# A change to a kernel

A Trainium2 kernel in raw Bass. Each change is traced through the code before it is run; then its result is given, and at the end why.

## The inputs

From the reference program:

~~~python
D_MODEL = 1024
BATCH = 1
SEQ = 512
DEPTH = 1
DEC_BATCH = 8
DEC_SEQ = 4
PAST_LEN = 4096
PAGE_SIZE = 128
S5_WIDTH = D_MODEL // 2
S5_GROUP = 16
S5_GROUPS = S5_WIDTH // S5_GROUP
S5_STATE = 64
MLA_HEADS = 8
QK_NOPE = 64
QK_ROPE = 32
V_DIM = 64
Q_LORA = 384
KV_LORA = 256
ROPE_BASE = 10000.0
Q_BLOCK = 128
D_FF = 2816
NORM_EPS = 1e-6
IN_WIDTH = S5_WIDTH + Q_LORA + KV_LORA + QK_ROPE + 2 * D_MODEL
SPLITS = (S5_WIDTH, S5_WIDTH + Q_LORA, S5_WIDTH + Q_LORA + KV_LORA,
          S5_WIDTH + Q_LORA + KV_LORA + QK_ROPE, S5_WIDTH + Q_LORA + KV_LORA + QK_ROPE + D_MODEL)
kernel_name = "hybrid_s5_mla_macaron_step"
~~~

The reference program's inputs, by name, type and shape:

~~~text
x_prompt: float32 [1, 512, 1024]
x_sample: float32 [8, 4, 1024]
cache_latent: float32 [1, 320, 128, 256]
cache_k_rope: float32 [1, 320, 128, 32]
state_ssm_re: float32 [1, 8, 32, 64]
state_ssm_im: float32 [1, 8, 32, 64]
page_table: int32 [8, 32]
g_ffn1: float32 [1, 1024]
w_ffn1_gate: float32 [1, 1024, 2816]
w_ffn1_up: float32 [1, 1024, 2816]
w_ffn1_down: float32 [1, 2816, 1024]
g_mix: float32 [1, 1024]
w_in: float32 [1, 1024, 3232]
s5_a_re: float32 [1, 32, 64]
s5_a_im: float32 [1, 32, 64]
s5_log_dt: float32 [1, 32]
s5_b_re: float32 [1, 32, 64, 16]
s5_b_im: float32 [1, 32, 64, 16]
s5_c_re: float32 [1, 32, 16, 64]
s5_c_im: float32 [1, 32, 16, 64]
s5_d: float32 [1, 32, 16]
w_glu: float32 [1, 512, 512]
b_glu: float32 [1, 512]
w_a_out: float32 [1, 512, 1024]
g_q: float32 [1, 384]
w_uq: float32 [1, 384, 8, 96]
g_kv: float32 [1, 256]
w_uk: float32 [1, 256, 8, 64]
w_uv: float32 [1, 256, 8, 64]
w_b_out: float32 [1, 512, 1024]
w_out: float32 [1, 1024, 1024]
g_ffn2: float32 [1, 1024]
w_ffn2_gate: float32 [1, 1024, 2816]
w_ffn2_up: float32 [1, 1024, 2816]
w_ffn2_down: float32 [1, 2816, 1024]
g_final: float32 [1024]
~~~

## The kernel

This version passes the check below. Parts that the changes do not touch are left out, as marked.

~~~python
import math
import numpy as np
import concourse.bass as bass
from concourse import mybir
FP = mybir.dt.float32
FR = mybir.dt.float32r
U32 = mybir.dt.uint32
I32 = mybir.dt.int32
ALU = mybir.AluOpType
ACT = mybir.ActivationFunctionType
AX = mybir.AxisListType
P = 128
# ... lines 13 to 16 left out
KC = D_MODEL // P
D_FF = 2816
BLOCKS = (6, 6, 6, 4)
NB = len(BLOCKS)
HEAD = 2
NLAST = BLOCKS[-1]
# ... lines 23 to 30 left out
Q_LORA, KV_LORA = 384, 256
# ... lines 32 to 34 left out
GRP = 4
# ... lines 36 to 44 left out
NRAW = 4
# ... lines 46 to 49 left out
def build(nc, a):
# ... lines 51 to 100 left out
    RX, RT, RH = 2 * KC * T4, 8 * T4, 2 * max(BLOCKS) * T4
# ... lines 102 to 110 left out
    hid_hi = inside("hid_hi", [max(BLOCKS), TOK], FR, rh, 0, RH)
    hid_lo = inside("hid_lo", [max(BLOCKS), TOK], FR, rh, max(BLOCKS) * T4, RH)
# ... lines 113 to 129 left out
    wl_hi = inside("wl_hi", [KC, NLAST, P], FR, rx, 0, RX)
    wl_lo = inside("wl_lo", [KC, NLAST, P], FR, rx, 16384, RX)
    lh_hi = inside("lh_hi", [NLAST, TOK], FR, tail, 0, TAIL)
    lh_lo = inside("lh_lo", [NLAST, TOK], FR, tail, NLAST * T4, TAIL)
# ... lines 134 to 141 left out
    assert early >= 2 * NLAST * T4 and early >= 2 * H7 and early >= 8 * T4
# ... lines 143 to 195 left out
    s_new = inside("s_new", [DEC_BATCH * NEW], FP, rw, 4096, RW)
    pt_new = inside("pt_new", [DEC_BATCH * HT], FP, rw, 5120, RW)
    kr = [at("kr%d" % i, [UJ, PAGE], FP, raw_at + 8192 + 1024 * i) for i in range(4)]
    NKR = len(kr)
    p_n = at("p_n", [2, UJ * PAGE], FP, raw_at + 12288)
    pt_n = at("pt_n", [2, UJ * P], FP, raw_at + 14336)
    NKV = 3
    def kv_place(v, page):
        f = v * UNIT % RING
        if f + UNIT <= RING:
            return f + page
        return page if page < GRP else f + page - GRP
    v_p = inside("v_p", [4, H * VD], FP, rt, 0, RT)
    k_h = [inside("k_h0", [SEQ], FP, rt, 8192, RT), inside("k_h1", [SEQ], FP, rt, 10240, RT), inside("k_h2", [SEQ], FP, rw, 14720, RW)]
    w_uk = inside("w_uk", [LC, H * NOPE], FP, rt, 12288, RT)
    diag = inside("diag", [2, P], FP, rt, 16384, RT)
    w_uv = inside("w_uv", [LC, H * VD], FP, rw, 0, RW)
    p_p = inside("p_p", [2, SEQ], FP, rw, 0, RW)
    pt_p = inside("pt_p", [2, SEQ], FP, rw, 4096, RW)
    o_t = inside("o_t", [UC, TOK], FP, rh, 8 * T4, RH)
    NG = 3
    gate_m = inside("gate_m", [NG, TOK], FP, rw, 8192, RW)
    NA = NG + 2
    gate_a = inside("gate_a", [2, TOK], FP, rs, 2048, RS)
    gate_b = [inside("gate_b%d" % x, [KC // 2, TOK], FP, start, offset, size)
              for x, (start, offset, size) in enumerate(((rh, 8192, RH), (rx, 8 * T4, RX)))]
    z_hi = inside("z_hi", [UC, TOK], FR, rx, 0, RX)
    z_lo = inside("z_lo", [UC, TOK], FR, rx, 4 * T4, RX)
    g_hi = inside("g_hi", [UC, TOK], FR, rx, 8 * T4, RX)
    g_lo = inside("g_lo", [UC, TOK], FR, rx, 12 * T4, RX)
    a_part = inside("a_part", [KC, TOK], FP, rx, 0, RX)
    w_uv2 = inside("w_uv2", [LC, H * VD], FP, rh, 2048, RH)
    m_hi = inside("m_hi", [KC, TOK], FR, rs, 0, RS)
    o_hi = inside("o_hi", [UC, TOK], FR, rs, 8 * T4, RS)
    o_lo = inside("o_lo", [UC, TOK], FR, rs, 12 * T4, RS)
    m_lo = inside("m_lo", [KC, TOK], FR, rs, 16 * T4, RS)
    olat = inside("olat", [LC, H, NEW], FP, rs, 24 * T4, RS)
    comb = inside("comb", [256], FP, rs, 24 * T4 + 2048, RS)
    sel = inside("sel", [DEC_BATCH, HT], FP, rh, 2048 + 4096, RH)
    b_part = inside("b_part", [2, TOK], FP, rt, 4 * T4, RT)
    merged = inside("merged", [2, TOK], FP, rt, 6 * T4, RT)
    h_kept = nc.dram_tensor("h_kept", [P, KC, TOK], FP, kind="Internal").ap()
    gates = nc.dram_tensor("gates", [2 * KC, P, TOK], FP, kind="Internal").ap()
    e = nc.alloc_psum_tensor("e", [P, 4, 512], FP)
    d = nc.alloc_psum_tensor("d", [P, 2, 2, 512], FP)
    GU = [2 * n for n in BLOCKS]
    MIX = ("u0", "u1", "c0", "c1", "c2", "g0", "u2", "u3", "g1", "r", "v0", "g2", "v1", "g3")
    NGP = 4
    S_MIX = 2 * D_FF // P + NB * KC
    S_Q = S_MIX + len(MIX)
    S_G = S_Q + H // 2
    S_GLU = S_G + 2 * KC - NGP
    S_A = S_GLU + UC // 2
    S_B = S_A + KC // 2
    S_OUT = S_B + KC // 2
    S_FFN2 = S_OUT + KC
    T_Q = S_MIX + len(MIX)
    T_B = T_Q + H
# ... lines 254 to 266 stand in the diff
    ORDER = []
    for n in range(NU):
        ORDER += [("P1", n), ("P7", n)] + [("P3", n - 1)] * (n > 0) + [("P6", n), ("P2", n)] + [("P4", n - 1)] * (n > 0) + [("P5", n)]
    ORDER += [("P3", NU - 1), ("P4", NU - 1)]
    NP = len(ORDER)
    T_LAST = T_FFN2 + 2 * HEAD + NP
    AT = {x: k for k, x in enumerate(ORDER)}
    KIND = {"P1": 0, "P2": 1, "P3": 2, "P5": 3, "P6": 4, "P7": 5, "P4": 6}
    X_ORDER = (0, 5, 4, 3, 1, 2, 6)
    def tile_of(j):
        b = next(b for b in range(NB) if j < sum(BLOCKS[:b + 1]))
        j0, nb = sum(BLOCKS[:b]), BLOCKS[b]
        return j if b + 1 == NB else j0 + (j - j0) // 2 + nb // 2 * ((j - j0) % 2)
    HELD = {"A11": (0, 5), "X": (1, 6), "A12": (2, 7), "A22": (3, 9, 10), "Y": (4, 8)}
    FROM = {"P1": "A11", "P2": "A12", "P7": "X", "P6": "A11", "P3": "A12", "P4": "A22", "P5": "Y"}
    READ = {"A11": (0, 0), "A12": (0, 1), "A22": (1, 1), "X": (0, 0), "Y": (1, 0)}
    ADDED = {"X": (1, 0), "Y": (1, 1)}
    LAST_READ = {"A11": "P6", "A12": "P3", "X": "P7", "A22": "P4", "Y": "P5"}
    LAST_HELD = (("X", NU), ("A11", NU), ("A22", NU), ("Y", NU), ("X", NU + 1), ("A12", NU), ("A11", NU + 1), ("A22", NU + 1))
    def weight_block(n, row, half):
        kind, where = UNITS2[n]
        if kind == "g":
            return a["w_gu2"][2 * tile_of(where) + row][:, half * KC // 2 * P:(half + 1) * KC // 2 * P]
        b, i = where
        w = BLOCKS[0] // 2 * P
        src, c = (a["w_d2a"], half * w) if b == 0 else (a["w_d2b"], (2 * (b - 1) + half) * w)
        return src[2 * i + row][:, c:c + w]
    def held(n, x):
        return HELD[x][n % len(HELD[x])]
    def wide(n, x):
        return wr[held(n, x)][:, 0:steps(n), :]
    def landed(n, x):
        name, first = WR_IN[held(n, x)]
        return sem[name], first + 16 * (n // len(HELD[x]) + 1)
    def added(n, x):
        return sem["acc_%s%d" % (x.lower(), n % 2)], 16 * (n // 2 + 1)
    def dense(n):
        return UNITS2[n][0] == "d"
    def pair_of(n):
        return UNITS2[n][1]
    def steps(n):
        return BLOCKS[0] // 2 if dense(n) else KC // 2
    def read_last(n, x):
        sums = {"A11": [(S.s4_sum, n + 1)], "X": [(S.s2_sum, n + 1)]}
        return [after("w_lod", AT[LAST_READ[x], n] + 1)] + sums.get(x, [])
    def before(n, x):
        return n - len(HELD[x])
    def before_unit(n, kind):
        return sum(1 for m in range(n) if UNITS2[m][0] == kind)
    def bank(n, x):
        i = 3 * (n % 2) + x
        return e[:, i, 0:HALF] if i < 3 else d[:, (i - 3) // 2, (i - 3) % 2, 0:HALF]
    def hidden_steps(q):
        if q == 0:
            return AT["P7", 2], AT["P3", 1], AT["P2", 2], AT["P4", 1]
        n = UNIT_OF["g", 2 * q + 1]
        b = next(b for b in range(NB) if q < sum(BLOCKS[:b + 1]) // 2)
        if b and q == sum(BLOCKS[:b]) // 2:
# ... lines 325 to 345 stand in the diff
    JOBS = J_A + 2 * KC
    Y_BANK = (2, 2, 2, 0)
    def jobs(n):
        if n < 22:
            return [2 + n]
        if n < 23:
            return []
        if n < 27:
            return [J_GLU + 2 * (n - 23), J_GLU + 2 * (n - 23) + 1]
        if n < 28:
            return []
        if n < 4 * H:
            return [J_A + 2 * (n - 28), J_A + 2 * (n - 28) + 1]
        return list(range(J_POST, JOBS))
    J_POST = J_A + 8
    def new_bank(r, k):
        return d[:, 0, k, :] if r else e[:, k, :]
    def job_bank(k):
        return d[:, 0, 0, 0:HALF] if k >= J_POST and (k - J_POST) % 2 == 0 else e[:, 3, 0:HALF]
    def branch_place(r):
        return gate_a[:, r % NA, :] if r % NA < 2 else gate_m[:, r % NA - 2, :]
    def job_slot(k):
        if k < J_GLU:
            return S_G + k // 2
        return S_GLU + (k - J_GLU) // 4 if k < J_A else S_A + (k - J_A) // 4
    def ends_slot(k):
        return k + 1 == JOBS or job_slot(k + 1) != job_slot(k)
    def raw_pos(s):
        return s % 2 if S_G <= s < S_OUT else s % NRAW
    def raw_count(s):
        p = raw_pos(s)
        first = sum(1 for x in range(p, S_G, NRAW))
        two = sum(1 for x in range(S_G + p, S_OUT, 2)) if p < 2 else 0
        if s < S_G:
            return s // NRAW + 1
        if s < S_OUT:
            return first + (s - S_G) // 2 + 1
        return first + two + (s - S_OUT) // NRAW + 1
    def raw_before(s):
        if S_G + 2 <= s < S_OUT + 2:
            return s - 2
        if s == S_G or s == S_G + 1:
            return s - 2
        if s == S_OUT + 2 or s == S_OUT + 3:
            return S_G - 6 + (s - S_OUT)
        return s - NRAW
    def last_tile(s):
        if s < S_Q:
            return s
        if s < S_G:
            return T_Q + 2 * (s - S_Q) + 1
        if s < S_OUT:
            return T_B + 2 * (s - S_B) + 1
        return T_OUT + s - S_OUT
    def slot_chunks(s):
        if s < S_MIX:
            r = s
            for nb in BLOCKS:
                if r < 2 * nb:
# ... lines 405 to 441 left out
    LATER = {"slu": ("silu_done", sum(BLOCKS)), "mul": ("hid_done", sum(BLOCKS)), "h7h": ("hidh_done", sum(BLOCKS)), "h7l": ("hidl_done", sum(BLOCKS)),
             "w_hid": ("glu_act", UC), "w_lod": ("zg_done", UC), "pr": ("tile_done", T_FFN2 + 2 * HEAD),
             "xn_done": ("x_ready", 3 * KC), "xt_done": ("m_ready", KC), "x7h": ("xhi_done", 3 * KC), "x7l": ("cq_ready", QC),
             "c11": ("pp_scaled", 4 * H), "c12": ("exp_done", 4 * H), "c21": ("hj_evac", JOBS), "c22": ("un_o", UNITS), "hvt": ("q_done", H), "p1_out": ("k_done", H // 2)}
    sem.update({new_: sem[old] for new_, (old, first) in LATER.items()})
    def after(name, n):
        old, first = LATER[name]
        return sem[old], first + n
    WR_IN = ([("unit_in%d" % i, 16 * UNIT * len(range(i, UNITS, NKV))) for i in range(NKV)] +
# ... lines 451 to 456 left out
    def _(sp):
# ... lines 458 to 464 left out
        def slots(s0, src, count, n, first=0):
            assert s0 % NRAW == 0
            whole = count // NRAW
            if whole:
                with sp.Fori(0, whole) as i:
                    for r in range(NRAW):
                        sp.wait_ge(S.lo_done, s0 + r - NRAW + 1 + NRAW * i)
                        sp.dma_start(raw[:, r, 0:n, :], src[first + r + NRAW * i].rearrange("p (c n) -> p c n", n=P)
                                     ).then_inc(sem["raw_in%d" % r], 16)
            for r in range(whole * NRAW, count):
                slot(s0 + r, src[first + r], n)
        first = a["w_gu1"][0].rearrange("p (c n) -> p c n", n=P)
        load(gains[:, :], a["gains"], S.gains_in)
        load(raw[:, 0, 0:4, :], first[:, 0:4, :], S.raw_first)
        load(raw[:, 0, 4:8, :], first[:, 4:8, :], S.raw_in0)
# ... lines 480 to 492 left out
        def ffn_slots():
            s, g, c = 0, 0, 0
            for b, nb in enumerate(BLOCKS):
                k = NRAW if b == 0 else 0
                slots(s + k, a["w_gu1"], GU[b] - k, 8, first=g + k)
                s, g = s + GU[b], g + GU[b]
                down, o = (a["w_d1a"], 0) if b == 0 else (a["w_d1b"], c - BLOCKS[0])
# ... lines 500 to 632 left out
        for i in range(2 * HEAD):
# ... lines 634 to 639 left out
        for t, n, x in sorted((7 * n + when[x], n, x) for n in range(2, NU) for x in HELD):
            weight_load(n, x)
        for m in range(KC):
# ... lines 643 to 646 left out
            sp.dma_start(wr[i][:, 0:NLAST, :], a["w_d2b"][m, :, (BLOCKS[1] + BLOCKS[2]) * P:].rearrange("p (c n) -> p c n", n=P)
# ... lines 648 to 654 left out
    def _(act):
# ... lines 656 to 705 left out
        def ffn(norm, g_next, norm_next):
            s, t, f = 0, 0, 0
            for b, nb in enumerate(BLOCKS):
                def gate_up(i, last=False, first=False):
                    for r in range(4):
                        if r != 1 or not first:
                            split_hi(s + r + 2, t + r + 1 + 4 * i, i, nb if last and r >= 2 else 8)
                        if r == 0 and first:
# ... lines 714 to 722 left out
                gate_up(0, first=b == 0)
# ... lines 724 to 728 left out
                for m in range(KC):
# ... lines 730 to 734 left out
                    if b == NB - 1:
# ... lines 736 to 740 left out
        def part_hi(k):
            if k >= NP + KC:
                return
            if k >= NP:
                x, n = LAST_HELD[k - NP]
                act.wait_ge(*landed(n, x))
                act.wait_ge(*after("pr", L_FREE + 1))
                nc.scalar.copy(wl_hi[:, k - NP, :, :], wr[held(n, x)][:, 0:NLAST, :]).then_inc(S.w_hid, 1)
# ... lines 749 to 751 left out
            if typ == "P6":
                act.wait_ge(S.s2_sum, n + 1)
            elif typ == "P3":
# ... lines 755 to 763 left out
            nc.scalar.copy(ws_hi[k % NWS][:, 0:steps(n), :], wide(n, x)).then_inc(S.w_hid, 1)
        def x7_split_hi(i):
            x = X_ORDER[i]
            if x in (0, 1, 2):
                act.wait_ge(*after("xn_done", {0: 1, 2: 3, 1: 4}[x]))
            else:
                act.wait_ge(*after("xt_done", {5: 1, 3: 2, 4: 3, 6: 4}[x]))
            src = {0: xn[:, 0, :, :], 1: xn[:, 2, :, :], 2: xn[:, 3, :, :], 3: xn[:, 1, :, :], 4: xn[:, 0, :, :], 5: x_t1[:, :, :], 6: xn[:, 2, :, :]}[x]
            nc.scalar.copy(x7_hi[:, x, :, :], src).then_inc(S.x7h, 1)
        def hidden_hi(q):
            act.wait_ge(*after("hvt", q + 1))
            c = q % (BLOCKS[0] // 2)
            nc.scalar.copy(h7_hi[c][:, 0:3, :], hv[:, 0:3, :]).then_inc(S.h7h, 1)
            nc.scalar.copy(h7_hi[c][:, 3:7, :], hv[:, 3:7, :]).then_inc(S.h7h, 1)
        def last_hidden_hi(i):
            if i == NLAST - 1:
                act.wait_ge(*after("mul", sum(BLOCKS)))
            else:
                act.wait_ge(*after("mul", sum(BLOCKS) - NLAST + i + 1))
            nc.scalar.copy(halves(lh_hi[:, i, :]), hv[:, 1:3, :] if i % 2 else hv[:, 0:8:7, :]).then_inc(S.h7h, 1)
        def silu_first(n):
            act.wait_ge(*after("c11", n + 1))
            j = pair_of(n)
            nc.scalar.activation(sl[j % NSL][:, 0:HALF], sl[j % NSL][:, 0:HALF], ACT.Silu).then_inc(S.slu, 1)
        def ffn2():
            s, t = S_FFN2, T_FFN2
            def product_out(k):
                typ, n = ORDER[k]
                act.wait_ge(*after("pr", k + 1))
                if not dense(n):
                    j = pair_of(n)
                    if typ == "P1":
                        if j >= NSL:
                            act.wait_ge(*after("mul", j - NSL + 1))
                        nc.scalar.copy(sl[j % NSL][:, 0:HALF], bank(n, 0)).then_inc(S.p1_out, 1)
                    if typ == "P7":
                        nc.scalar.copy(upb[j % NSL][:, HALF:TOK], bank(n, 2)).then_inc(S.p7_out, 1)
                    if typ == "P6":
                        nc.scalar.copy(upb[j % NSL][:, 0:HALF], bank(n, 0)).then_inc(S.p6_out, 1)
                    if typ == "P3":
                        nc.scalar.activation(sl[j % NSL][:, HALF:TOK], bank(n, 0), ACT.Silu).then_inc(S.c12, 1)
            root(N_FFN2, 0, D_MODEL)
            split_hi(s + 2, t + 1, n=8)
            split_hi(s + 3, t + 2, n=8)
            x7_split_hi(0)
            act.wait_ge(S.evac, t + 1)
            nc.scalar.activation(sl[0][:, :], sl[0][:, :], ACT.Silu).then_inc(S.slu, 1)
            x7_split_hi(1)
            part_hi(4)
            part_hi(5)
            x7_split_hi(2)
            x7_split_hi(3)
            part_hi(6)
            part_hi(7)
            product_out(0)
            x7_split_hi(4)
            product_out(1)
            product_out(2)
            x7_split_hi(5)
# ... lines 823 to 831 stand in the diff
                    silu_first(n)
                if k in HI_AT:
                    hidden_hi(HI_AT[k])
                if k == L_FREE:
                    last_hidden_hi(0)
                    last_hidden_hi(1)
                if k == L_THIRD:
                    last_hidden_hi(2)
            nc.scalar.activation(stat[:, 0, 0:1], lane[:, 1:2], ACT.Sqrt)
            last_hidden_hi(3)
            last_down(E_LAST)
        X_PARTS = ((0, 1), (1, 2), (2, 4), (4, 6), (6, 8))
        for i, (c0, c1) in enumerate(X_PARTS):
            nc.scalar.dma_start(h[:, c0:c1, :], a["x"][:, c0:c1, :]).then_inc(sem["x_in%d" % i], 16)
        act.wait_ge(S.root_cell, 1)
        nc.scalar.activation(silu[:, 0, 0:1], silu[:, 0, 0:1], ACT.Sqrt)
        act.wait_ge(S.gains_in, 16)
        for k in range(KC):
            for i, (c0, c1) in enumerate(X_PARTS):
                if k == c0:
                    act.wait_ge(sem["x_in%d" % i], 16)
            scaled_hi(x_hi[:, k, :], h[:, k, :], G_FFN1 + k)
            if k == 0:
                act.wait_ge(S.raw_first, 16)
                nc.scalar.copy(w_hi[:, 0, 0:4, :], raw[:, 0, 0:4, :]).then_inc(S.hi_first, 1)
            if k == 2:
                act.wait_ge(S.raw_in0, 16)
                nc.scalar.copy(w_hi[:, 0, 4:8, :], raw[:, 0, 4:8, :]).then_inc(S.hi_done, 1)
        split_hi(1, None)
        for k in range(KC):
            square(N_FFN1, k, h[:, k, :])
        act.wait_ge(S.ones_in, 32)
        ffn(N_FFN1, G_MIX, N_MIX)
        def scan_out(c):
            act.wait_ge(S.y_pe, c + 1)
            b = Y_BANK[c]
            nc.scalar.copy(z[:, c, :].rearrange("p (k b s) -> p k b s", b=2, s=2),
                           e[:, b:b + 2, 0:HALF].rearrange("p b (s k) -> p k b s", s=2)).then_inc(S.y_out, 1)
        def gate_keep(g, t):
            act.wait_ge(S.evac, t + 1)
            nc.scalar.dma_start(gates[g], gbuf[:, g % 2, :]).then_inc(sem["gp_out%d" % (g % 2)], 16)
        def latent_square(norm, k, t, src):
            act.wait_ge(S.evac, t + 1)
            square(norm, k, src)
        for i, m in enumerate(MIX):
            t = S_MIX + i
            split_hi(t + 2, t + 1)
            if m == "u0":
                root(N_MIX, 0, D_MODEL)
                nc.scalar.activation(trigq[:, :], trig[:, :], ACT.Copy, scale=SCALE).then_inc(S.trig_done, 1)
            if m == "c0":
                latent_square(N_Q, 0, t, cq[:, 0, :])
            if m == "c1":
                latent_square(N_Q, 1, t, cq[:, 1, :])
            if m == "c2":
                latent_square(N_Q, 2, t, cq[:, 2, :])
            if m == "g0":
                gate_keep(0, t)
                root(N_Q, 0, Q_LORA)
# ... lines 891 to 1047 left out
    def _(pool):
# ... lines 1049 to 1072 left out
        def ffn():
            t, f = 0, 0
            for b, nb in enumerate(BLOCKS):
# ... lines 1076 to 1082 left out
                with pool.Fori(0, nb // 2 - (b == NB - 1)) as i:
                    for j in range(2):
                        chunk(j, i)
                if b == NB - 1:
# ... lines 1087 to 1096 left out
                if b == NB - 1:
# ... lines 1098 to 1102 left out
        def ffn2():
            for n, x in ((0, "Y"), (1, "X"), (1, "Y")):
                add_block(n, x)
            for n in range(-1, NU):
                if 2 <= n + 2 < NU:
                    add_block(n + 2, "X")
                if 2 <= n + 2 < NU:
# ... lines 1110 to 1123 left out
        def phase_table(first, end):
            w = first
# ... lines 1126 to 1211 left out
    def _(dve):
# ... lines 1213 to 1263 left out
        def ffn(norm, g_next, x_count):
            s, t, f = 0, 0, 0
            for b, nb in enumerate(BLOCKS):
                def gate_up(i, last=False, first=False):
                    for r in range(4):
                        split_lo(s + r + 2, i, nb if last and r >= 2 else 8)
                        if r == 0 and first:
                            inverse(norm, rstd)
                        dst = (gate, up)[r % 2][:, r // 2, :]
                        src = e[:, 2:4, 0:HALF] if first and r == 2 else d[:, r % 2, :, 0:HALF]
                        dve.wait_ge(S.tile_done, t + r + 1 + 4 * i)
                        nc.vector.tensor_tensor(halves(dst), src, halves(rstd[:, :]), ALU.mult).then_inc(S.evac, 1)
                gate_up(0, first=b == 0)
# ... lines 1277 to 1281 left out
                if b == NB - 1:
# ... lines 1283 to 1289 left out
                for m in range(KC):
# ... lines 1291 to 1294 left out
                    if b == NB - 1:
# ... lines 1296 to 1309 left out
        def part_lo(k):
# ... lines 1311 to 1313 left out
            if k >= NP + 6:
                dve.wait_ge(*after("mul", sum(BLOCKS) - 1))
            if k >= NP:
                nc.vector.tensor_tensor(wl_lo[:, k - NP, :, :], wr[held(*LAST_HELD[k - NP][::-1])][:, 0:NLAST, :], wl_hi[:, k - NP, :, :].bitcast(FP),
# ... lines 1318 to 1322 left out
            if typ == "P7":
                dve.wait_ge(*landed(n, "A22"))
                dve.wait_ge(*after("w_lod", AT["P1", n] + 1))
                nc.vector.tensor_tensor(wide(n, "A11"), wide(n, "X"), wide(n, "A22"), ALU.add).then_inc(S.s2_sum, 1)
            if typ == "P2":
# ... lines 1328 to 1330 left out
        def x7_split_lo(i):
            x = X_ORDER[i]
            dve.wait_ge(*after("x7h", i + 1))
            src = {0: xn[:, 0, :, :], 1: xn[:, 2, :, :], 2: xn[:, 3, :, :], 3: xn[:, 1, :, :], 4: xn[:, 0, :, :], 5: x_t1[:, :, :], 6: xn[:, 2, :, :]}[x]
            nc.vector.tensor_tensor(x7_lo[:, x, :, :], src, x7_hi[:, x, :, :].bitcast(FP), ALU.subtract).then_inc(S.x7l, 1)
# ... lines 1336 to 1343 left out
        def multiplied(j):
            dve.wait_ge(*after("slu", j + 1))
            if j >= HEAD:
                n = UNIT_OF["g", j]
                dve.wait_ge(*after("c12", n + 1))
                dve.wait_ge(*after("c21", n + 1))
                dve.wait_ge(*after("c22", n + 1))
            else:
                dve.wait_ge(S.evac, T_FFN2 + 2 * j + 2)
            q = j // 2
            if q >= 1:
                dve.wait_ge(*after("h7l", 2 * min(q, NQ)))
            if q > NQ:
                dve.wait_ge(*after("h7l", 2 * NQ + 1 + j % 2))
            nc.vector.tensor_tensor(hv[:, 1:3, :] if j % 2 else hv[:, 0:8:7, :], halves(sl[j % NSL][:, :]), halves(upb[j % NSL][:, :]),
                                    ALU.mult).then_inc(S.mul, 1)
# ... lines 1360 to 1365 left out
        def hidden_lo(q, i):
            c = q % (BLOCKS[0] // 2)
            r = (slice(0, 3), slice(3, 7))[i]
            dve.wait_ge(*after("h7h", 2 * q + i + 1))
            nc.vector.tensor_tensor(h7_lo[c][:, r, :], hv[:, r, :], h7_hi[c][:, r, :].bitcast(FP), ALU.subtract).then_inc(S.h7l, 1)
        def last_hidden_lo(i):
            dve.wait_ge(*after("h7h", 2 * NQ + i + 1))
            nc.vector.tensor_tensor(halves(lh_lo[:, i, :]), hv[:, 1:3, :] if i % 2 else hv[:, 0:8:7, :], halves(lh_hi[:, i, :]).bitcast(FP),
                                    ALU.subtract).then_inc(S.h7l, 1)
        def add_half(n, row, x, src, scale, done, *after):
            m = 2 * pair_of(n)[1] + row
            out = last_half(h[:, m, :], x)
            for w in after:
                dve.wait_ge(*w)
            nc.vector.scalar_tensor_tensor(out=out, in0=src, scalar=scale, in1=out, op0=ALU.mult, op1=ALU.add).then_inc(done, 1)
        def product_out(typ, n):
            if dense(n):
                if typ == "P1":
                    add_half(n, 0, 0, bank(n, 0), 0.5, S.p1_out)
                if typ == "P2":
                    add_half(n, 0, 0, bank(n, 1), 0.5, S.c11, after("p1_out", n + 1))
                if typ == "P7":
                    add_half(n, 1, 1, bank(n, 2), 0.5, S.p7_out)
                if typ == "P6":
                    add_half(n, 1, 0, bank(n, 0), -0.5, S.p6_out)
                if typ == "P5":
                    add_half(n, 1, 1, bank(n, 0), -0.5, S.c22, (S.p7_out, n + 1))
                if typ == "P3":
                    add_half(n, 0, 1, bank(n, 0), 0.5, S.c12)
                if typ == "P4":
                    add_half(n, 1, 0, bank(n, 2), 0.5, S.c21, (S.p6_out, n + 1))
                return
            j = pair_of(n)
            if typ == "P2":
                dve.wait_ge(*after("p1_out", n + 1))
                out = sl[j % NSL][:, 0:HALF]
                nc.vector.tensor_tensor(out, out, bank(n, 1), ALU.add).then_inc(S.c11, 1)
            if typ == "P5":
                dve.wait_ge(S.p7_out, n + 1)
                out = upb[j % NSL][:, HALF:TOK]
                nc.vector.tensor_tensor(out, out, bank(n, 0), ALU.subtract).then_inc(S.c22, 1)
            if typ == "P4":
                dve.wait_ge(S.p6_out, n + 1)
                out = upb[j % NSL][:, 0:HALF]
                nc.vector.tensor_tensor(out, bank(n, 2), out, ALU.subtract).then_inc(S.c21, 1)
        def ffn2():
            s, t = S_FFN2, T_FFN2
            def evacuate(r):
                dve.wait_ge(S.tile_done, t + r + 1)
                dst = (sl, upb)[r % 2][r // 2][:, :]
                nc.vector.tensor_tensor(halves(dst), dtile(t + r), halves(rstd[:, :]), ALU.mult).then_inc(S.evac, 1)
            dve.wait_ge(S.rms_done, N_FFN2 + 1)
            for x in range(2):
                ins = nc.vector.reciprocal(last_half(rstd[:, :], x), last_half(rms[:, :], x))
            link(ins)
            evacuate(0)
            split_lo(s + 2, n=8)
            x_scaled(0, 0)
            x_scaled(1, 1)
            split_lo(s + 3, n=8)
            evacuate(1)
            x_scaled(2, 3)
            x_sum(x_t1[:, :, :], xn[:, 1, :, :], xn[:, 3, :, :], ALU.subtract, 1)
            x_sum(xn[:, 1, :, :], xn[:, 0, :, :], xn[:, 1, :, :], ALU.subtract, 2)
            x7_split_lo(0)
            x_sum(xn[:, 0, :, :], x_t1[:, :, :], xn[:, 0, :, :], ALU.subtract, 3)
            x7_split_lo(1)
# ... lines 1433 to 1440 stand in the diff
            part_lo(6)
            x7_split_lo(5)
            for k in (3, 4):
# ... lines 1444 to 1449 stand in the diff
                    product_out(typ, n)
                part_lo(k + NWS)
                if k == 0:
                    x_sum(xn[:, 2, :, :], xn[:, 2, :, :], xn[:, 0, :, :], ALU.add, 4)
                if k == 2:
                    x7_split_lo(6)
                if k in SUMS_AT:
                    hidden_sums(SUMS_AT[k])
                if k in LO_A_AT:
                    hidden_lo(LO_A_AT[k], 0)
                if k in LO_B_AT:
                    hidden_lo(LO_B_AT[k], 1)
                for j in MULTIPLIED_AT.get(k, ()):
                    multiplied(j)
                if k == L_FREE:
                    last_hidden_lo(0)
                    last_hidden_lo(1)
                if k == L_THIRD:
                    last_hidden_lo(2)
            j = sum(BLOCKS) - 1
            dve.wait_ge(*after("c12", NU))
            dve.wait_ge(*after("c21", NU))
            nc.vector.tensor_tensor(hv[:, 1:3, :], halves(sl[j % NSL][:, :]), halves(upb[j % NSL][:, :]), ALU.mult).then_inc(S.mul, 1)
            last_hidden_lo(3)
            last_down(T_LAST)
        def p(x):
            return s5p[:, x, :]
        def tt(o, x, y, op):
            link(nc.vector.tensor_tensor(o, x, y, op))
        def complex_product(out, x, y, n):
            t0, t1, t2, t3 = (z_tmp[:, i, 0:n, :] for i in range(4))
            nc.vector.tensor_tensor(t0, x[0], y[0], ALU.mult)
            nc.vector.tensor_tensor(t1, x[1], y[1], ALU.mult)
            nc.vector.tensor_tensor(t2, x[0], y[1], ALU.mult)
            link(nc.vector.tensor_tensor(t3, x[1], y[0], ALU.mult))
            nc.vector.tensor_tensor(out[0], t0, t1, ALU.subtract)
            link(nc.vector.tensor_tensor(out[1], t2, t3, ALU.add))
        def s5_parameters(m):
            A = [apow[:, 1, x, :] for x in range(2)]
            if m == 0:
                dve.wait_ge(S.s5_act, 1)
                nc.vector.tensor_tensor(p(TH), p(AIM), p(DT), ALU.mult)
                link(nc.vector.tensor_tensor(p(TA), p(ARE), p(DT), ALU.mult))
                nc.vector.engine_nop().then_inc(S.s5_dve, 1)
                dve.wait_ge(S.pt_in, 32)
                nc.vector.tensor_scalar(pt_sb[0:1, :], pt_sb[0:1, :], 0, POOL - 1, ALU.max, ALU.min)
                nc.vector.tensor_scalar(gidx32[:, :], gidx[:, :], float(ROPE), lane[:, 0:1], ALU.mult, ALU.add).then_inc(S.idx_done, 1)
            if m == 1:
                link(nc.vector.tensor_scalar(p(NTURN), p(TH), 1.0 / (2 * math.pi), ROUND, ALU.mult, ALU.add))
                link(nc.vector.tensor_scalar(p(NTURN), p(NTURN), -ROUND, None, ALU.add))
                for c in TWO_PI:
                    link(nc.vector.scalar_tensor_tensor(out=p(TH), in0=p(NTURN), scalar=-c, in1=p(TH), op0=ALU.mult, op1=ALU.add))
                link(nc.vector.tensor_scalar(p(TH), p(TH), PI, -PI, ALU.min, ALU.max))
                nc.vector.engine_nop().then_inc(S.s5_dve, 1)
            if m == 2:
                dve.wait_ge(S.s5_act, 3)
                tt(p(COST), p(SHALF), p(SHALF), ALU.mult)
                link(nc.vector.tensor_scalar(p(COST), p(COST), -2.0, 1.0, ALU.mult, ALU.add))
                nc.vector.engine_nop().then_inc(S.s5_dve, 1)
# ... lines 1509 to 1794 left out
        def branch_low(first, end):
            for c in range(first, end):
# ... lines 1797 to 1900 left out
        merged_lo(KC - 1)
        dve.wait_ge(S.h_in, 16)
        for m in range(KC):
            t = T_OUT + m
            split_lo(S_OUT + m + 2, n=8)
            dve.wait_ge(S.tile_done, t + 1)
            nc.vector.tensor_tensor(halves(h[:, m, :]), dtile(t), halves(h[:, m, :]), ALU.add).then_inc(S.evac, 1)
            dve.wait_ge(S.xhi_done, 2 * KC + m + 1)
            pair = 2 * (m // (KC // 2))
            nc.vector.tensor_tensor(halves(x_lo[:, m, :]), xn[:, pair:pair + 2, m % (KC // 2), :], halves(x_hi[:, m, :]).bitcast(FP),
                                    ALU.subtract).then_inc(S.x_ready, 1)
            if m >= KC - 3:
                part_lo(m - KC + 3)
        part_lo(3)
        ffn2()
    @block.tensor
    def _(pe):
        mm = nc.tensor.matmul
        def products(par, pos, c0, nk, xh, xl, wait_x=None, value=0, ks=None, out=None):
            out = d[:, par, :, 0:HALF] if out is None else out
            for k in range(nk) if ks is None else ks:
                if wait_x is not None:
                    pe.wait_ge(wait_x, value + k + 1)
                for w, x in ((w_hi, xh), (w_hi, xl), (w_lo, xh)):
                    for b in range(2):
                        first = k == 0 and x is xh and w is w_hi
                        stop = k == nk - 1 and w is w_lo
                        ins = mm(out[:, b, :], w[:, pos, c0 + k, :], x[:, k, b * HALF:(b + 1) * HALF], start=first, stop=stop)
            return ins
        def tile(s, t, pos, c0, nk, xh, xl, i_s=0, i_t=0, free=True, **kw):
            pe.wait_ge(S.lo_done, s + 1 + i_s)
            if free:
                pe.wait_ge(S.evac, t - 1 + i_t)
            products(t % 2, pos, c0, nk, xh, xl, **kw).then_inc(S.tile_done, 1)
        def column_sums(norm, bank, before=None):
            if before is not None:
                pe.wait_ge(*before)
            pe.wait_ge(S.sum_done, SUM0[norm + 1] if norm < N_FIN else SUM0[N_FIN] + KC - 1)
            for b in range(2):
                ins = mm(e[:, bank + b, 0:HALF], ones[:, :], m_sum[:, b * HALF:(b + 1) * HALF], start=True, stop=True)
            ins.then_inc(S.ss_done, 1)
        def last_products(x, m, ks):
            for k in ks:
                for w, v in ((wl_hi, lh_hi), (wl_hi, lh_lo), (wl_lo, lh_hi)):
                    ins = mm(last_bank(x, m), w[:, m, k, :], last_half(v[:, k, :], x), start=k == 0 and v is lh_hi and w is wl_hi,
                             stop=k == NLAST - 1 and w is wl_lo)
            return ins
        def last_sums(x):
            pe.wait_ge(S.sum_done, SUM0[N_FIN] + (KC - 2) * (x + 1))
            pe.wait_ge(S.sq_done, SQ0[N_FIN] + KC * (x + 1))
            for i, o in enumerate(LAST):
                mm(e[:, 0, 3 * x + i:3 * x + i + 1], f_sum[:, x, o:o + P], ones[:, 0:1], start=True, stop=False)
                ins = mm(e[:, 0, 3 * x + i:3 * x + i + 1], f_sq[:, KC - 1, o:o + P], ones[:, 0:1], start=False, stop=True)
            ins.then_inc(S.ss_done, 1)
        def last_spread(x):
            for i in range(len(LAST)):
                o, w = (i * P, P) if i < 2 else (2 * P, HALF - 2 * P)
                pe.wait_ge(S.fin_diag, 3 * x + i + 1)
                ins = mm(e[:, 1 + x, o:o + w], ones[:, :], t_diag[:, x, o:o + w], start=True, stop=True)
# ... lines 1960 to 1966 stand in the diff
                    pe.wait_ge(*after("c21", NU - 1))
                if m == 5:
                    pe.wait_ge(*after("c11", NU))
                if m == 6:
                    pe.wait_ge(*after("c12", NU))
# ... lines 1972 to 1982 stand in the diff
            for m in range(KC):
                last_products(0, m, [nb - 1]).then_inc(S.tile_done, 1)
            for m in range(KC):
                pe.wait_ge(S.evac, t + LAST_FREE[m])
                last_products(1, m, range(nb)).then_inc(S.tile_done, 1)
                if m == 3:
                    last_sums(0)
                if m == 5:
                    last_spread(0)
            pe.wait_ge(S.evac, t + 2 * KC)
            last_sums(1)
            last_spread(1)
        def product(k):
            typ, n = ORDER[k]
            pe.wait_ge(*after("w_lod", k + 1))
            if n >= 2:
                older = n - 2
                if typ == "P1":
                    pe.wait_ge(*after("c12", older + 1))
                if typ == "P2":
                    pe.wait_ge(*after("c11", older + 1))
                if typ == "P7":
                    pe.wait_ge(*after("c21", older + 1))
            if typ == "P6":
                pe.wait_ge(*after("p1_out", n + 1))
            if typ == "P5":
                pe.wait_ge(S.p6_out, n + 1)
            if typ in ("P3", "P4"):
                pe.wait_ge(*after("c22", n + 1))
            if typ == "P4" and not dense(n):
                pe.wait_ge(S.p7_out, n + 1)
            x = KIND[typ]
            if dense(n):
                pe.wait_ge(*after("h7l", 2 * (BLOCKS[0] // 2) * (pair_of(n)[0] + 1)))
            elif n < 2:
                pe.wait_ge(*after("x7l", X_ORDER.index(x) + 1))
            out = bank(n, {"P2": 1, "P7": 2, "P4": 2}.get(typ, 0))
            for c in range(steps(n)):
                xh, xl = (h7_hi[c][:, x, :], h7_lo[c][:, x, :]) if dense(n) else (x7_hi[:, x, c, :], x7_lo[:, x, c, :])
                for w, v in ((ws_hi, xh), (ws_hi, xl), (ws_lo, xh)):
                    ins = mm(out, w[k % NWS][:, c, :], v, start=typ in ("P1", "P2", "P7") and c == 0 and w is ws_hi and v is xh,
                             stop=c == steps(n) - 1 and w is ws_lo, skip_group_check=typ in ("P6", "P5", "P3", "P4"))
            ins.then_inc(S.pr, 1)
        def ffn2(norm, x_count, before):
            s, t = S_FFN2, T_FFN2
            tile(s, t, 0, 0, KC, x_hi, x_lo, wait_x=S.x_ready, value=x_count)
            column_sums(norm, 0, before)
            for r in range(1, 2 * HEAD):
                tile(s + r, t + r, r % 2, 0, KC, x_hi, x_lo)
            pe.wait_ge(S.rms_done, norm + 1)
            for k in range(NP - 2):
                if ORDER[k] == ("P1", 1):
                    pe.wait_ge(S.evac, t + 2 * HEAD)
                product(k)
            last_down(E_LAST)
        def ffn(norm, x_count, before):
            s, t, f = 0, 0, 0
            for b, nb in enumerate(BLOCKS):
                wx = dict(wait_x=S.x_ready, value=x_count) if b == 0 else {}
                if t == 0:
                    pe.wait_ge(S.lo_first, 1)
                    products(0, 0, 0, KC, x_hi, x_lo, ks=range(4), **wx)
                    pe.wait_ge(S.lo_done, 1)
                    products(0, 0, 0, KC, x_hi, x_lo, ks=range(4, KC), **wx).then_inc(S.tile_done, 1)
# ... lines 2047 to 2062 left out
                for r, ks in ((0, range(nb - 1)), (1, range(nb // 2))):
                    pe.wait_ge(S.lo_done, s + r + 1)
                    pe.wait_ge(S.evac, t + r - 1)
                    products(r, r, 0, nb, hid_hi, hid_lo, ks=ks, **hid_in)
                products(0, 0, 0, nb, hid_hi, hid_lo, ks=[nb - 1], **hid_in).then_inc(S.tile_done, 1)
                products(1, 1, 0, nb, hid_hi, hid_lo, ks=range(nb // 2, nb)).then_inc(S.tile_done, 1)
# ... lines 2069 to 2258 left out
        def unit_scores(v):
# ... lines 2260 to 2264 left out
            for c in range(LC):
                for g in range(GRP):
                    first, second = kv_place(v, g), kv_place(v, GRP + g)
                    mm(e[32 * g:32 * g + 32, v % 2, 0:UJ * PAGE], qlat[:, c, b, :],
                       kv[:, first:second + 1:second - first, c * PAGE:(c + 1) * PAGE], start=c == 0, stop=False)
# ... lines 2270 to 2385 left out
def laid_out(i):
# ... lines 2387 to 2392 left out
    for n in (1, 2):
        g, u_, dn = (one["w_ffn%d_%s" % (n, w)] for w in ("gate", "up", "down"))
        out["w_gu%d" % n] = np.stack([chunks(g), chunks(u_)], 1).reshape(-1, P, D_MODEL)
        cut = BLOCKS[0] * P
# ... lines 2397 to 2403 left out
    first = np.concatenate([kr_w, w_in[:, lat:lat + KV_LORA], w_in[:, S5_WIDTH:lat], w_in[:, :S5_WIDTH]], 1)
    out["w_in"] = chunks(first)
# ... lines 2406 to 2478 left out
~~~

## The check

Each version is built for the chip and then run in the instruction-level simulator with its race detector on. The run must end, and the outputs must be finite and agree with the reference within bounds. A version can fail by a data race, a semaphore race, a deadlock, NaN or inf, wrong values, a read of memory that it has not written, or a refusal by the build. The simulator fills memory that was never written with NaN and refuses most reads of bytes that still belong to an earlier tile.

## Change 1, to the kernel above

~~~diff
--- before.py
+++ after.py
@@ -254,13 +254,13 @@
     T_OUT = T_B + KC
     T_FFN2 = T_OUT + KC
     E_LAST = T_FFN2 + 2 * HEAD
-    AHEAD = 3
+    AHEAD = (0, 3, 3, 2)
     UNITS2 = []
     for b, nb in enumerate(BLOCKS):
         j0 = sum(BLOCKS[:b])
-        UNITS2 += [("g", j) for j in range(j0, j0 + nb) if j >= HEAD and not (b and j < j0 + AHEAD)]
+        UNITS2 += [("g", j) for j in range(j0, j0 + nb) if j >= HEAD and j >= j0 + AHEAD[b]]
         if b + 1 < NB:
-            UNITS2 += [("g", j) for j in range(j0 + nb, j0 + nb + AHEAD)]
+            UNITS2 += [("g", j) for j in range(j0 + nb, j0 + nb + AHEAD[b + 1])]
             UNITS2 += [("d", (b, i)) for i in range(KC // 2)]
     NU = len(UNITS2)
     UNIT_OF = {j: n for n, j in enumerate(UNITS2)}
@@ -325,21 +325,21 @@
             free = AT["P4", UNIT_OF["d", (b - 1, KC // 2 - 1)]]
             return free - 5, free, free + 1, free + 2
         return AT["P7", n + 2], AT["P3", n + 1], AT["P5", n + 2], AT["P3", n + 2]
+    L_FREE = AT["P4", UNIT_OF["d", (NB - 2, KC // 2 - 1)]]
+    L_THIRD = AT["P4", NU - 2]
     def multiplied_at(j):
         if j < HEAD:
-            return (AT["P1", 0], AT["P5", 1])[j]
+            return AT["P5", 1]
         n = UNIT_OF["g", 2 * (j // 2) + 1]
-        if n + 2 < NU and UNITS2[n + 2][0] == "d" and j % 6 < 2:
-            return AT["P5", n + 1 + KC // 2]
-        return AT["P5", n + 1] if n + 1 < NU else AT["P5", NU - 1]
+        if j >= BLOCKS[0] and j % BLOCKS[0] < 2:
+            return AT["P5", UNIT_OF["d", (j // BLOCKS[0] - 1, KC // 2 - 1)]]
+        return AT["P5", n + 1] if n + 1 < NU else L_THIRD
     NQ = (sum(BLOCKS) - NLAST) // 2
     SUMS_AT, HI_AT, LO_A_AT, LO_B_AT = ({hidden_steps(q)[i]: q for q in range(NQ)} for i in range(4))
     assert len(SUMS_AT) == len(HI_AT) == len(LO_A_AT) == len(LO_B_AT) == NQ and len(set(BLOCKS[:-1])) == 1
     MULTIPLIED_AT = {}
-    for j in range(sum(BLOCKS) - 1):
+    for j in range(1, sum(BLOCKS) - 1):
         MULTIPLIED_AT.setdefault(multiplied_at(j), []).append(j)
-    L_FREE = AT["P4", UNIT_OF["d", (NB - 2, KC // 2 - 1)]]
-    L_THIRD = AT["P5", NU - 1]
     W_IN = {"r": 0, "v0": 1, "v1": 2, "c0": 3, "c1": 4, "c2": 5, "u0": 6, "u1": 7, "u2": 8, "u3": 9}
     J_GLU = 2 * (2 * KC - NGP)
     J_A = J_GLU + 2 * UC
@@ -823,9 +823,11 @@
             act.wait_ge(S.evac, t + 3)
             nc.scalar.activation(sl[1][:, :], sl[1][:, :], ACT.Silu).then_inc(S.slu, 1)
             for k, (typ, n) in enumerate(ORDER):
-                if k > 2:
+                if k > 2 and k != AT["P1", 1]:
                     product_out(k)
                 part_hi(k + NWS)
+                if k == 1:
+                    product_out(AT["P1", 1])
                 if k == 2:
                     x7_split_hi(6)
                 if typ == "P5" and not dense(n):
@@ -1433,8 +1435,8 @@
             x7_split_lo(2)
             x_scaled(3, 2)
             x7_split_lo(3)
+            x7_split_lo(4)
             part_lo(4)
-            x7_split_lo(4)
             evacuate(2)
             evacuate(3)
             part_lo(5)
@@ -1444,6 +1446,7 @@
                 dve.wait_ge(*after("pr", k + 1))
                 product_out(*ORDER[k])
             part_lo(7)
+            multiplied(0)
             for k, (typ, n) in enumerate(ORDER):
                 dve.wait_ge(*after("pr", k + 1))
                 if k not in (3, 4):
@@ -1960,7 +1963,7 @@
             ins.then_inc(S.fin_rep, 1)
         def last_down(t):
             nb = NLAST
-            def first(m):
+            def first(m, ks=range(nb - 1)):
                 if m in (2, 3):
                     pe.wait_ge(*after("c12", NU - 1))
                 if m == 4:
@@ -1972,11 +1975,13 @@
                 if m == 7:
                     pe.wait_ge(*after("c21", NU))
                 pe.wait_ge(*after("w_lod", NP + m + 1))
-                last_products(0, m, range(nb - 1))
-            pe.wait_ge(*after("h7l", 2 * NQ + nb - 1))
-            first(0)
+                last_products(0, m, ks)
+            pe.wait_ge(*after("h7l", 2 * NQ + nb - 2))
+            first(0, range(nb - 2))
             product(NP - 2)
             product(NP - 1)
+            pe.wait_ge(*after("h7l", 2 * NQ + nb - 1))
+            last_products(0, 0, [nb - 2])
             for m in range(1, KC):
                 first(m)
             pe.wait_ge(*after("h7l", 2 * NQ + nb))
~~~

### Trace

1. The hunks in order.
 - `AHEAD` becomes `(0, 3, 3, 2)`, which changes `UNITS2` and `UNIT_OF`.
 - `L_FREE` and `L_THIRD` move, `multiplied_at` is rewritten, and j=0 leaves `MULTIPLIED_AT`.
 - ACT evacuates ("P1", 1) at k=1 (p1_out, `sl`).
 - DVE runs `x7_split_lo(4)` before `part_lo(4)` (x7l, w_lod).
 - DVE runs `multiplied(0)` before the main loop (`hv`, mul).
 - `first` in `last_down` takes `ks`. PE waits for h7l at 2*NQ+2, multiplies chunks 0 and 1 of m=0, runs the last two products, then does chunk 2.

2. The unit list.
 - g2..g5 are n=0..3, g6..g8 are 4..6, and d(0,*) is 7..10.
 - g9..g11 are 11..13, g12..g14 are 14..16, and d(1,*) is 17..20.
 - g15..g17 are 21..23, g18 and g19 are 24 and 25, and d(2,*) is 26..29.
 - g20 and g21 are 30 and 31.
 
 NU stays 32. Only n=26..30 differ from before: g20 was 26 and d(2,*) was 27..30. `LAST_HELD` indexes by NU, so it picks the same `wr` slots.

3. Positions. For n≥1, P1=7n-2, P7=7n-1, P3(n-1)=7n, P6=7n+1, P2=7n+2, P4(n-1)=7n+3 and P5=7n+4. P3(31)=222, P4(31)=223 and NP=224. L_FREE is P4(29)=213 (was 220). L_THIRD is P4(30)=220 (was 221).

4. Multiply schedule.
 - j=1 is at 11, 2 and 3 at P5(2)=18, 6 and 7 at P5(10)=74, 12 and 13 at P5(20)=144, 18 and 19 at P5(29)=207, and 20 at 220.
 - Could 18 overwrite `hv` before pair 8 is split? Pair 8 has g17 at n=23, so its last low half is at P3(25)=182. `multiplied(18)` also waits for h7l 2*min(9,9)=18. Closed.
 - The first pair has low halves at P2(2)=16 and P4(1)=17, before 18. The keys stay distinct, so the length assert holds.

5. x7 reorder. `x7_split_lo(4)` waits for x7h 5.
 - ACT reaches `x7_split_hi(4)` after `product_out(0)`, which waits for pr 1. Is there a cycle with DVE, which has not done `part_lo(4)`?
 - PE product(0) needs w_lod 1 (`part_lo(0)`, before ffn2), x7l 1, and the four head tiles. Tile r=3 needs evac t+2 and the split of s+3; `evacuate(0)`, `evacuate(1)` and both `split_lo` calls precede.
 - `x7_split_hi(4)` takes x=1 and waits for xn_done 4. The fourth `x_scaled(3, 2)` precedes it on DVE. ACT's `part_hi(4..7)` have printed waits only on sums already formed by parts 1 and 3; lines inside `part_hi` are left out.
 - `product_out(0)` handles j=2. A wait on mul there would have blocked p1_out, hence P6(0) and pr 4, in the passing order too, so NSL is at least 3.
 
 No cycle.

6. `multiplied(0)` before the loop. It needs slu 1 (ACT, right after evac t+1) and evac T_FFN2+2 (`evacuate(1)`). DVE has already waited for pr 5. It now precedes `part_lo(8)` and the fourth `x_sum`, which reads xn pairs 0 and 2. Does `hv` share bytes with xn pair 0? The placement of `hv` is left out. Pair 2 stays live until k=2 and was live under the old write as well. Nothing printed shows an overlap.

7. Early `product_out(5)` on ACT at k=1. It waits for pr 6 and, with NSL 3, for mul 1 because j=3 reuses `sl[0]`.
 - mul 1 comes from step 6, before the DVE loop.
 - PE product(5) needs w_lod 6 (`part_lo(5)`, pre-loop), evac t+4 (`evacuate(3)`, pre-loop), x7l 1, and products 3 and 4. Product 3 needs x7l 5, given in step 5. Product 4 needs p6_out 1 from `product_out(2)`, pre-loop on ACT.
 - ACT before that runs `part_hi(8)` (P6,1), needing s2_sum 2 from `part_lo(6)`, pre-loop. `part_hi(9)` is P2(1).
 - `x7_split_hi(6)` now follows this wait. It feeds P4(0) at k=10, later than pr 6, and DVE meets `x7_split_lo(6)` only at k=2.
 - `part_hi(13)` reuses slot 5 and needs pr 6, already waited for.
 - p1_out still counts 1 then 2 on one engine.
 
 Closed.

8. `lh` and `wl` at the new L_FREE. ACT and DVE write `lh` rows 0 and 1 at k=213 after pr 214. The dense products of unit 29 end at exactly P4(29)=213, so h7 is no longer read. `wl_hi` is first written at ACT k=216, after pr≥217. Gate units 30 and 31 still read x7. Could `wl` overlap x7? Under the old gate of pr 221, products 221 to 223 read x7 rows 3, 2 and 6 while `wl` could be written. The placement of x7 is left out, but `L_FREE` is the last dense product in both versions, which fits h7 in that region. No printed line puts x7 there.

9. `sl`/`upb` slots and the third chunk.
 - g20 at ACT 208 waits for mul 18, and g21 at 215 waits for mul 19. Both are given by DVE 207.
 - `multiplied(20)` at DVE 220 needs slu 21 (ACT 214), c12 31 (ACT 217), c21 31 (just issued), c22 31 (DVE 214) and h7l 19 (k=213). All are earlier.
 - `last_hidden_hi(2)` on ACT 220 waits for mul 21, after its own `part_hi(228)`, which DVE's `part_lo(228)` needs first. No cycle.
 - `part_lo(NP+6)` at 222 waits for mul 21, given at 220.

10. Shared counters at 29→30. For c12, DVE increments 30 at k=210 and ACT increments 31 at k=217. PE P1(31) at 215 waits for c12 30 and ACT waits for pr 218, so they are ordered. For p1_out, P6(29) waits for 30 before ACT's 208.

11. `last_down`. PE waits for h7l 18+2=20, given at k=213, then w_lod 225, given by DVE 216. Which bank does m=0 use? `last_bank` is left out. The units use e0, e1, e2, d00, d01 and d10. The guards in `first` cover m=2..7: c12 31 and c21 31 for unit 30's banks, and c11 32, c12 32 and c21 32 for unit 31's. So m=0 and 1 fit the two banks no unit uses, e3 and d11, whose last readers were evacuated long before.
 - Chunk 0 alone has start. Products 222 and 223 go to unit 31's banks, so by the Trainium skill's PSUM page the written-bits of m=0's bank are not cleared.
 - Chunk 2 follows h7l 21 and chunk 3 follows h7l 22. No chunk is lost or repeated.
 - Product 222 needs c22 32 from DVE 221. DVE gets there after `last_hidden_lo(2)`, which needs ACT 220 only. Both need pr 222, which PE gave before `last_down`.
 - m≥1 still follows h7l 21.

12. Every wait traced has an earlier, independent supplier, and dense reads end where the `lh` writes begin. The riskiest new access is `lh_hi` over old operands seven products earlier, and `wl_hi` four, closed by `act.wait_ge(*after("pr", k + 1))` at k=L_FREE. The open residue is the unseen placement of `hv` and of x7, where a race would appear. The forecast is a pass.

Verdict before the run: it passes the check (chance of passing: 83 in 100).

### Result

The version deadlocked.

~~~text
DeadlockException: Deadlock detected!
simulate(): machine quiescent with 25 timeline(s) still parked — deadlock:
  core 0 I-18529: parked on SemWait { wait: SyncWait { sync_type: semaphore, id: 158, ant_name: Some("hidl_done"), wait_mode: sem_ge_imm, wait_value: Some(40), wait_reg: None }, receive_overhead_ns: 29 }
  core 0 I-2987: parked on SemWait { wait: SyncWait { sync_type: semaphore, id: 224, ant_name: Some("zg_done"), wait_mode: sem_ge_imm, wait_value: Some(193), wait_reg: None }, receive_overhead_ns: 0 }
  core 0 I-5203: parked on SemWait { wait: SyncWait { sync_type: semaphore, id: 147, ant_name: Some("tile_done"), wait_mode: sem_ge_imm, wait_value: Some(299), wait_reg: None }, receive_overhead_ns: 4 }
  core 0 I-6283: parked on SemWait { wait: SyncWait { sync_type: semaphore, id: 126, ant_name: Some("x_in3"), wait_mode: sem_ge_imm, wait_value: Some(256), wait_reg: None }, receive_overhead_ns: 8 }
[cut]
~~~

## Trying a fix

The printed part of the cut message has one timeline on `hidl_done` 40 and another on `tile_done` 299. With `LATER` these are h7l 18 (22+18) and pr 181 (118+181). `AHEAD[2] = 2`, which step 2 lays out, makes unit 26 dense, so P1(26) is product 180. It needs h7l 2*3*3 = 18. Pair 8 ends with g17 at n=23, and `hidden_steps(8)` puts its second `hidden_lo` at P3(25) = 182. DVE must pass pr 181 before that, while product 180 waits for the split: a cycle. Step 4 has the 182 but never sets it against 180. A repair must give h7l 18 by step 179. P5(25) = 179 already holds the first half. The other block-ending pairs have 42 before 47 and 112 before 117.

~~~diff
--- before.py
+++ after.py
@@ -325,5 +325,5 @@
             free = AT["P4", UNIT_OF["d", (b - 1, KC // 2 - 1)]]
             return free - 5, free, free + 1, free + 2
-        return AT["P7", n + 2], AT["P3", n + 1], AT["P5", n + 2], AT["P3", n + 2]
+        return AT["P7", n + 2], AT["P3", n + 1], AT["P5", n + 2], AT["P5" if dense(n + 3) else "P3", n + 2]
     L_FREE = AT["P4", UNIT_OF["d", (NB - 2, KC // 2 - 1)]]
     L_THIRD = AT["P4", NU - 2]
~~~

Only pair 8 moves. Both its low halves now run at DVE 179, in order, after pr 180, so h7l 18 no longer needs product 180. ACT gives h7h 18 at step 175, fed by DVE 174. Key 179 is unused in `LO_B_AT`, and the previous dense block ended at 150, so the h7 rows are free. The risk is a second fault in the steps after 180, such as the earlier `L_FREE` or the split m=0 chain, which the first run never reached. Chance of passing: 86 in 100.

The patched version passed the check.

The run confirms that the moved split ends the cycle and that no further fault shows in the simulator; it was not run on a chip. The try misnames an index: "`AHEAD[2] = 2`" should read `AHEAD[3]`, since `AHEAD` is `(0, 3, 3, 2)`. The patch cures the fault: product 180 now waits for splits that DVE starts after pr 180, which does not depend on product 180. By the printed waits, earlier steps such as P6(25) = 176 and P4(24) = 178 would also fit. The body of `hidden_sums` and the placement of `hv` and of the h7 rows are left out, so the try's "fed by DVE 174" and "the h7 rows are free" rest on the printed calls and on the run.

## Why change 1 failed

The rule comes from the code's own waits: a dense unit's `pe.wait_ge` on h7l must be met by DVE steps below that unit's P1, because DVE passes step k only after `dve.wait_ge(*after("pr", k + 1))`. With three units ahead, the first dense P1 was P1(27) = 187, after 182, and that slack protected these lines. A chip would likely hang too (not run), as the Trainium skill's "Debugging Trainium Hangs" names unsatisfiable semaphore waits as a cause.

The trace in hindsight. The miss is in step 4. Its position 182 is right, but it tested "its last low half is at P3(25)=182" only against the overwrite of `hv` by `multiplied(18)` at 207. The other consumer of the same counter, PE's `pe.wait_ge(*after("h7l", 2 * (BLOCKS[0] // 2) * (pair_of(n)[0] + 1)))`, was evaluated in no step, though steps 2 and 3 held both numbers that it needed: d(2,*) from 26, and P1 = 7n-2.

Step 8 looked at where the dense products end, not at where they begin. Step 12's "Every wait traced has an earlier, independent supplier" left out this wait because it had not been traced. Its "The open residue is the unseen placement of `hv` and of x7" is false, since this cycle was open too, and so is its forecast of a pass.

Step 9 has a harmless slip. mul 18 comes from `multiplied(17)` at P5(24) = 172, and mul 19 comes from DVE 207. Step 11 has another in "Both need pr 222": DVE 221 needs it, but ACT 220 needs only pr 221.

The patched version leaves blocks 0 and 1 alone, since they still have three units ahead and keep their margin. Only the block followed by two units lost it.

To carry over. When a change moves a consumer earlier, or a supplier later, in a hand-made schedule, compare each wait value with the schedule position of the increment that supplies it. The wait can never be met if the supplying engine must first wait for that consumer's own result. Do this for every consumer of that counter and for every block, above all the one whose lead was shortened.
